# A change to a kernel

A Trainium2 kernel in Tile. Each change is traced through the code before it is run; then its result is given, and at the end why.

## The inputs

From the reference program:

~~~python
D_MODEL = 1024
BATCH = 1
SEQ = 256
DEPTH = 2
RWKV_HEADS = 8
RWKV_HEAD_DIM = 64
RWKV_WIDTH = RWKV_HEADS * RWKV_HEAD_DIM
DECAY_LORA = 64
ICLR_LORA = 64
GATE_LORA = 128
RWKV_GN_EPS = 64e-5
RWKV_COLS = 3 * RWKV_WIDTH + DECAY_LORA + ICLR_LORA + GATE_LORA
RWKV_SPLITS = (RWKV_WIDTH, 2 * RWKV_WIDTH, 3 * RWKV_WIDTH, 3 * RWKV_WIDTH + DECAY_LORA, 3 * RWKV_WIDTH + DECAY_LORA + ICLR_LORA)
NSA_Q_HEADS = 8
NSA_KV_HEADS = 2
NSA_GROUP = NSA_Q_HEADS // NSA_KV_HEADS
NSA_HEAD_DIM = 64
NSA_WIDTH = NSA_Q_HEADS * NSA_HEAD_DIM
CMP_STRIDE = 16
CMP_BLOCK = 2 * CMP_STRIDE
CMP_HIDDEN = 256
SEL_BLOCK = 64
SEL_TOPK = 16
WINDOW = 512
Q_BLOCK = 128
FORCE_SCORE = 1e4
NEG_INF = -1e30
ROPE_THETA = 500000.0
ROPE_DIM = NSA_HEAD_DIM // 4
KV_COLS = 6 * NSA_KV_HEADS * NSA_HEAD_DIM
NSA_GATE_COLS = 3 * NSA_Q_HEADS
MERGE_COLS = 2 * D_MODEL
IN_COLS = RWKV_COLS + NSA_WIDTH + KV_COLS + NSA_GATE_COLS + MERGE_COLS
N_EXPERTS = 16
N_GROUPS = 4
TOP_K = 2
D_EXPERT = 512
~~~

The reference program's inputs, by name, type and shape:

~~~text
x: float32 [1, 256, 1024]
c: float32 [1, 1024]
w_ada: float32 [2, 1024, 6144]
b_ada: float32 [2, 6144]
norm_g: float32 [2, 2, 1024]
w_in: float32 [2, 1024, 5144]
b_in: float32 [2, 5144]
rwkv_mu: float32 [2, 1792]
rwkv_w0: float32 [2, 512]
rwkv_w2: float32 [2, 64, 512]
rwkv_a0: float32 [2, 512]
rwkv_a2: float32 [2, 64, 512]
rwkv_g2: float32 [2, 128, 512]
rwkv_k_k: float32 [2, 512]
rwkv_k_a: float32 [2, 512]
rwkv_r_k: float32 [2, 8, 64]
rwkv_gn_g: float32 [2, 512]
rwkv_gn_b: float32 [2, 512]
qk_norm_g: float32 [2, 4, 64]
cmp_pos: float32 [2, 2, 32, 64]
cmp_w1: float32 [2, 2, 2048, 256]
cmp_w2: float32 [2, 2, 256, 64]
w_up_rwkv: float32 [2, 512, 1024]
w_up_nsa: float32 [2, 512, 1024]
w_out: float32 [2, 1024, 1024]
router_w: float32 [1024, 16]
router_b: float32 [16]
exp_w_gate: float32 [2, 16, 1024, 512]
exp_w_up: float32 [2, 16, 1024, 512]
exp_w_down: float32 [2, 16, 512, 1024]
~~~

## The kernel

This version passes the check below. Parts that the changes do not touch are left out, as marked.

~~~python
import itertools
import math
from contextlib import ExitStack, contextmanager
import numpy as np
import concourse.bass as bass
import concourse.tile as tile
from concourse import mybir
from concourse._compat import with_exitstack
F32 = mybir.dt.float32
F32R = mybir.dt.float32r
I32 = mybir.dt.int32
AF = mybir.ActivationFunctionType
ALU = mybir.AluOpType
AX = mybir.AxisListType
T = 256
D = 1024
L = 2
NK = D // 128
NE = 16
NPAIR = NE // 2
ORDER = (0, 1, 6, 7, 2, 3, 4, 5)
CAP = 64
LATER = 0
PW = (2,)
STEPS = "a p0 p1 a i0 a i1 k c0 a b p2 a i2 c1 h a p3 a i3 c2 a c3 a q z m4 r"
MS, MP, MQ = 0, 0, 0
XB = 4
RA_N, RB_N, RC_N = 3, 5, 6
NEG = -1e30
TINY = float(np.finfo(np.float32).tiny)
DEC = 0.5 * math.exp(-0.5)
GELU_C = math.sqrt(2.0 / math.pi)
MAGIC = float(0x5F3759DF)
V_ADA, V_NG, V_BIN, V_MU, V_W0, V_A0, V_KK, V_KA, V_RK, V_GNG, V_GNB, V_BM, V_C = (
    0, 48, 64, 78, 92, 96, 100, 104, 108, 112, 116, 120, 136)
NV = 144
C_ID, C_B64, C_TRI, C_SM, C_AM, C_CM, C_B8, C_LM = 0, 128, 256, 384, 640, 896, 1024, 1152
C_BM, C_DJ, C_IO, C_RM, C_LOW, C_COS, C_SIN, C_CC, C_CS, C_RI = (
    1536, 1552, 1560, 1816, 2072, 2088, 2104, 2120, 2128, 2136)
C_ST = 2138
NCST = 2170
R_B, R_G = 0, 1304
NR = 1304 + 256
M_WA, M_G2, M_C2, M_CP, M_WG = 0, 512, 1024, 1280, 1312
NM = 1312 + 192
def _rope(pos):
    inv = np.power(np.float32(500000.0), -np.arange(8, dtype=np.float32) * np.float32(2.0) / np.float32(16))
    ang = pos.astype(np.float32)[:, None] * inv[None, :].astype(np.float32)
    return np.cos(ang).astype(np.float32), np.sin(ang).astype(np.float32)
def _constants():
    c = np.zeros((128, NCST), np.float32)
# ... lines 52 to 81 left out
    c[:32, C_CC:C_CC + 8] = np.tile(co, (2, 1))
    c[:32, C_CS:C_CS + 8] = np.tile(si, (2, 1))
    c[:, C_ST:C_ST + 32] = (p % 32)[:, None] == np.arange(32)[None, :]
    c[:, C_RI] = p >= 31
    c[:, C_RI + 1] = 1.0
    return c
@with_exitstack
def tile_trunk(ctx: ExitStack, tc: tile.TileContext, a: dict, layers=L, dump=None):
    nc = tc.nc
    ve, ac, po, pe, sp = nc.vector, nc.scalar, nc.gpsimd, nc.tensor, nc.sync
    dump = dump or (lambda *x: None)
    cst = ctx.enter_context(tc.tile_pool(name="cst", bufs=1))
    ringa = ctx.enter_context(tc.tile_pool(name="ringa", bufs=RA_N, reuse_waits="tile"))
    ringd = ctx.enter_context(tc.tile_pool(name="ringd", bufs=1, reuse_waits="tile"))
    lay = ctx.enter_context(tc.tile_pool(name="lay", bufs=1))
    tn = ctx.enter_context(tc.tile_pool(name="tn", bufs=2))
    phase = {}
    def psum_phase(name, **bufs):
        if phase:
            phase["stack"].close()
        phase["stack"] = ExitStack()
        phase["pool"] = phase["stack"].enter_context(
            tc.tile_pool(name="ps" + name, bufs=2, space=bass.MemoryType.PSUM, reuse_waits="tile"))
        phase["bufs"] = bufs
    def ps(tag):
        return phase["pool"].tile([128, 512], F32, name="ps_" + tag, tag=tag, bufs=phase["bufs"][tag])
    C = cst.tile([128, NCST], F32, name="C")
    ac.dma_start(C[:, 0:128], a["cst"][:, 0:128])
    ident = C[:, C_ID:C_ID + 128]
    ones = cst.tile([128, 128], F32, name="ones")
    ve.memset(ones, 1.0)
    mhalf = cst.tile([128, 1], F32, name="mhalf")
    ve.memset(mhalf, -0.5)
    xT = cst.tile([128, NK, T], F32, name="xT")
    crow = cst.tile([128, D], F32, name="crow")
    rw = cst.tile([128, NK * NE + NE], F32, name="rw")
    @contextmanager
    def later(n):
        tc.cur_priority += n
        yield
        tc.cur_priority -= n
    def load(name, *idx, pool=None):
        w = (pool or ringa).tile([128, 2048], F32, name="w", tag="w")
        src = a[name]
        for i in idx:
            src = src[i]
        sp.dma_start(w, src)
        return w
    def rsqrt_n(x, n, pool, parts=128):
        it = pool.tile([128, n], I32, name="rs_i", tag=f"rs_i{n}")[:parts]
        h = pool.tile([128, n], F32, name="rs_h", tag=f"rs_h{n}")[:parts]
        t = pool.tile([128, n], F32, name="rs_t", tag=f"rs_t{n}")[:parts]
        ve.tensor_scalar(it, x.bitcast(I32), 1, None, op0=ALU.logical_shift_right)
# ... lines 135 to 137 left out
        for i in range(3):
            ve.tensor_mul(t, y, y)
            ve.tensor_mul(t, t, h)
            y2 = pool.tile([128, n], F32, name="rs_y", tag=f"rs_y{n}_{i % 2}")[:parts]
            ve.scalar_tensor_tensor(y2, t, 1.5, y, op0=ALU.add, op1=ALU.mult)
            y = y2
        return y
    def rsqrt(x, n, pool, parts=128):
        if n not in PW:
            return rsqrt_n(x, n, pool, parts)
        y = pool.tile([128, n], F32, name="rs", tag=f"rs{n}")[:parts]
        po.tensor_tensor(y, x, mhalf[:parts].to_broadcast([parts, n]), op=ALU.pow)
        return y
    def bc(ap, shape):
        return ap.to_broadcast(shape)
    def load_vec(l):
        v = lay.tile([128, NV], F32, name="vec", tag="vec", bufs=2)
        ac.dma_start(v, a["vec"][l])
        return v
    def ada_begin(v):
        cs = lay.tile([128, NK], F32, name="cs", tag="cs")
        ac.activation(cs, v[:, V_C:V_C + 8], AF.Tanh, scale=0.5)
        ve.tensor_scalar(cs, cs, 0.5, 0.5, op0=ALU.mult, op1=ALU.add)
        ve.tensor_mul(cs, cs, v[:, V_C:V_C + 8])
        return cs
    def ada_piece(l, ci, mod, v):
        for r in range(2):
            w = load("ada", l, ci, r, pool=ringd).rearrange("p (j k) -> p j k", j=2)
            for j in range(2):
                o = 4 * ci + 2 * r + j
                ve.tensor_tensor_reduce(w[:, j, :], w[:, j, :], crow, 1.0, 0.0, op0=ALU.mult, op1=ALU.add,
                                        accum_out=mod[:, o:o + 1])
        ve.tensor_add(mod[:, ci * 4:ci * 4 + 4], mod[:, ci * 4:ci * 4 + 4], v[:, V_ADA + ci * 4:V_ADA + ci * 4 + 4])
    def sumsq(p, d, sq):
        ac.activation(sq, xT[:, d, :], AF.Square)
        for tt in range(2):
            pe.matmul(p[:, tt * 128:tt * 128 + 128], lhsT=sq[:, tt * 128:tt * 128 + 128], rhs=ones,
                      start=(d == 0 and tt == 0), stop=(d == NK - 1), skip_group_check=True)
    def norm_rs(p):
        ms = tn.tile([128, 2], F32, name="ms", tag="ms")
        ve.tensor_scalar(ms, p[:, 0:256:128], 1.0 / D, 1e-6, op0=ALU.mult, op1=ALU.add)
        return rsqrt(ms, 2, tn)
    def norm_gain(v, which, mod, sc0):
        G = tn.tile([128, NK], F32, name="ng", tag="ng")
        ve.scalar_tensor_tensor(G, mod[:, sc0:sc0 + 8], 1.0, v[:, V_NG + 8 * which:V_NG + 8 * which + 8],
                                op0=ALU.add, op1=ALU.mult)
        return G
    def rs_rows(rs):
        rx = tn.tile([128, 2, 128], F32, name="rx", tag="rx", bufs=1)
        ve.tensor_copy(rx, bc(rs.unsqueeze(2), [128, 2, 128]))
        pr = ps("tr")
        for tt in range(2):
            pe.transpose(pr[:, tt * 128:tt * 128 + 128], rx[:, tt, :], ident)
        r = lay.tile([128, T], F32, name="rsb", tag="rsb")
        ac.activation(r, pr[:, 0:T], AF.Copy)
        return r
    def norm_apply(hT, pr, G, mod, sh0):
        for k in range(NK):
            h = hT[:, k, 0:T]
            ve.scalar_tensor_tensor(h, xT[:, k, :], G[:, k:k + 1], pr[:, 0:T], op0=ALU.mult, op1=ALU.mult)
            ac.activation(h, h, AF.Identity, bias=mod[:, sh0 + k:sh0 + k + 1])
    def split(hi, lo, x):
        ac.activation(hi, x, AF.Copy)
        ve.tensor_sub(lo, x, hi.bitcast(F32))
    def split_w(pool, w):
        wh, wl = [pool.tile([128, NK, 128], F32R, name=f"w2{i}", tag=f"w2{i}") for i in range(2)]
        split(wh, wl, w)
        return wh, wl
    def mm3(out, w2, x2, ks=range(NK)):
        for k in ks:
            for i, j in ((0, 0), (1, 0), (0, 1)):
                pe.matmul(out, lhsT=w2[i][:, k, :], rhs=x2[j][:, k, :], start=(k == ks[0] and not (i or j)),
                          stop=(k == ks[-1] and j == 1), skip_group_check=True)
    persist = {}
    psum_phase("A0", mm=2, tr=2, rw=2, sq=1, rc=1)
    v = load_vec(0)
    sp.dma_start(xT, a["x"])
    cs = ada_begin(v)
    pss = ps("sq")
    for k in range(NK):
        sq = tn.tile([128, T], F32, name="nt1", tag="nt1")
        sumsq(pss, k, sq)
    persist["pr"] = rs_rows(norm_rs(pss))
    mod = lay.tile([128, 48], F32, name="mod", tag="mod", bufs=2)
    with tc.tile_pool(name="start", bufs=8, reuse_waits="tile") as start:
        csx = start.tile([128, NK, 32], F32, name="csx", tag="csx", bufs=1)
        ve.tensor_copy(csx, bc(cs.unsqueeze(2), [128, NK, 32]))
        part = start.tile([128, 1], F32, name="part", tag="part", bufs=1)
        ve.memset(part, 1.0 / 32)
        for ci in range(4):
            p = ps("mm")
            for r in range(2):
                w = load("ada0", ci, r, pool=start)
                for j in range(4):
                    pe.matmul(p[32 * j:32 * j + 32, :], lhsT=csx[:, 4 * r + j], rhs=w[:, 512 * j:512 * j + 512],
                              start=(r == 0), stop=(r == 1), skip_group_check=True)
            rows_ = start.tile([128, 512], F32, name="adar", tag="adar", bufs=2)
            ac.activation(rows_, p, AF.Copy)
            p = ps("tr")
            for j in range(4):
                pe.matmul(p[:, j:j + 1], lhsT=rows_[:, 128 * j:128 * j + 128], rhs=part, start=True, stop=True)
            ve.tensor_add(mod[:, ci * 4:ci * 4 + 4], p[:, 0:4], v[:, V_ADA + ci * 4:V_ADA + ci * 4 + 4])
    persist["mod"], persist["vec"] = mod, v
    sp.dma_start(crow, a["c"].to_broadcast([128, D]))
    with tc.tile_pool(name="silu", bufs=1) as silu:
        t = silu.tile([128, D], F32, name="t")
        ac.activation(t, crow, AF.Tanh, scale=0.5)
        ve.tensor_scalar(t, t, 0.5, 0.5, op0=ALU.mult, op1=ALU.add)
        ve.tensor_mul(crow, crow, t)
    sp.dma_start(C[:, 128:], a["cst"][:, 128:])
    for l in range(layers):
        mod, v = persist["mod"], persist["vec"]
        todo = [(l, ci, mod, v) for ci in range(4, 12)]
        if l + 1 < layers:
            mod2, v2 = lay.tile([128, 48], F32, name="mod", tag="mod", bufs=2), load_vec(l + 1)
            persist["mod"], persist["vec"] = mod2, v2
            todo += [(l + 1, ci, mod2, v2) for ci in range(4)]
        hT = lay.tile([128, NK, T + 1], F32, name="hT", tag="hT")
        norm_apply(hT, persist["pr"], norm_gain(v, 0, mod, 8), mod, 0)
        dump(f"h{l}", hT[:, :, 0:T])
        P = ExitStack()
        wk = P.enter_context(tc.tile_pool(name=f"wk{l}", bufs=1, reuse_waits="tile"))
        row = wk.tile([128, NR], F32, name="row")
        mis = wk.tile([128, NM], F32, name="mis")
# ... lines 262 to 266 left out
        hv = wk.tile([128, 8], F32, name="hv")
        ve.tensor_scalar(hv, v[:, V_W0:V_W0 + 8], 0.5, None, op0=ALU.mult)
        hka = wk.tile([128, 8], F32, name="hka")
        ve.tensor_scalar(hka[:, 0:4], v[:, V_KA:V_KA + 4], 0.5, None, op0=ALU.mult)
        ve.tensor_scalar(hka[:, 4:8], v[:, V_KA:V_KA + 4], -0.5, 1.0, op0=ALU.mult, op1=ALU.add)
        omu = wk.tile([128, 28], F32, name="omu")
        ve.tensor_scalar(omu[:, 0:14], v[:, V_MU:V_MU + 14], -1.0, 1.0, op0=ALU.mult, op1=ALU.add)
        ve.tensor_mul(omu[:, 14:28], omu[:, 0:14], v[:, V_BIN:V_BIN + 14])
        hbm = wk.tile([128, 16], F32, name="hbm")
        ve.tensor_scalar(hbm, v[:, V_BM:V_BM + 16], 0.5, None, op0=ALU.mult)
        yaT = wk.tile([128, 4, T], F32, name="yaT")
        ybT = wk.tile([128, 4, T], F32, name="ybT")
        win = persist.pop("win", {})
        def wcol(ci, l=l, win=win):
            if ci not in win:
                win[ci] = load("win", l, ci).rearrange("p (k n) -> p k n", k=NK)
            return win[ci]
        NA = ExitStack()
        nka = NA.enter_context(tc.tile_pool(name=f"nka{l}", bufs=1, reuse_waits="tile", side="right"))
        RP = ExitStack()
        rk3 = RP.enter_context(tc.tile_pool(name=f"ri{l}", bufs=1, reuse_waits="tile", side="right"))
        rk2 = RP.enter_context(tc.tile_pool(name=f"rk{l}", bufs=1, reuse_waits="tile", side="right"))
        RQ = ExitStack()
        rk1 = RQ.enter_context(tc.tile_pool(name=f"rp{l}", bufs=1, reuse_waits="tile"))
        def rt(shape, name, bufs=1, dt=F32):
            return (rk3 if name in ("Xs", "TT", "Tm", "Al") else rk2).tile([128] + shape, dt, name=name, tag=name, bufs=bufs)
        def rp(shape, name, bufs=1, dt=F32):
            return rk1.tile([128] + shape, dt, name=name, tag=name, bufs=bufs)
        def proj(col, j, out):
            ci, o = col
            w = wcol(ci)
            p = ps("mm")
            for k in range(NK):
                pe.matmul(p[:, 0:T], lhsT=w[:, k, o:o + 128], rhs=hT[:, k, 0:T], start=(k == 0), stop=(k == NK - 1))
            pb = rp([T + 1], "pb", 2)
            po.memset(pb[:, 0:1], 0.0)
            ac.activation(pb[:, 1:T + 1], p[:, 0:T], AF.Identity, bias=v[:, V_BIN + j:V_BIN + j + 1])
            t = rp([T], "pbt")
            ac.activation(t, p[:, 0:T], AF.Identity, scale=omu[:, j:j + 1], bias=omu[:, 14 + j:15 + j])
            ve.scalar_tensor_tensor(out, pb[:, 0:T], v[:, V_MU + j:V_MU + j + 1], t, op0=ALU.mult, op1=ALU.add)
# ... lines 307 to 309 left out
        TL = rp([2, T], "TL")
# ... lines 311 to 317 left out
        ve.tensor_scalar(sgl, sgl, 0.5, 0.5, op0=ALU.mult, op1=ALU.add)
# ... lines 319 to 329 left out
        def prep(p):
# ... lines 331 to 348 left out
            GP = rt([4, 65], "GP", 2)
# ... lines 350 to 375 left out
            BK = rp([4, 128], "BK", 1)
# ... lines 377 to 379 left out
            AR, AT, RB = ARs[p % 2], ATs[p % 2], RBs[p % 2]
# ... lines 381 to 393 left out
            SC = rt([4, 256], "SC", 2)
# ... lines 395 to 407 left out
            UV = rt([4, 128], "UV", 2)
# ... lines 409 to 417 left out
        def inverse(p, AR, AT, RB, SC, UV, bkt, GP, gT, bon):
# ... lines 419 to 428 left out
            AB = rt([8, 4, 8], "AB", 1)
            ac.activation(AB.rearrange("p s c t -> p (s c t)"), pab[:, 0:256], AF.Copy)
            X = rt([4, 8], "X", 2)
# ... lines 432 to 436 left out
            TT = rt([4, 128], "TT", 2)
# ... lines 438 to 444 left out
            for li in range(3):
# ... lines 446 to 456 left out
                if li < 2:
                    Tm, TTn = rt([4, 128], "Tm", 2), rt([4, 128], "TT", 2)
                    ve.tensor_sub(TTn, TT, p24)
                    TT = TTn
# ... lines 461 to 469 left out
        def chain(p, TTd, AR, AT, RB, SC, UV, bkt, GP, gT, bon):
            S = None
            pRY, pUS = ps("sq"), ps("rc")
            pR, pY = pRY[:, 0:256], pRY[:, 256:512]
            for c in range(4):
# ... lines 475 to 501 left out
                if c:
                    pe.matmul(pY[:, c * 64:c * 64 + 64], lhsT=AR[:, c, 128:256], rhs=S, start=False, stop=True,
                              skip_group_check=True)
                if c < 3:
                    S = Sn
            pY4 = pY.rearrange("p (c i) -> p c i", c=4)
            mean = rt([4], "mean")
            ve.tensor_reduce(mean, pY4, axis=AX.X, op=ALU.add)
            ve.tensor_scalar(mean, mean, 1.0 / 64, None, op0=ALU.mult)
            yc = rt([8, 32], "adx", 1).rearrange("p (c x) n -> p c (x n)", c=4)
# ... lines 512 to 514 left out
            var = rt([4], "var")
            ve.tensor_reduce(var, ysq, axis=AX.X, op=ALU.add)
            ve.tensor_scalar(var, var, 1.0 / 64, 64e-5, op0=ALU.mult, op1=ALU.add)
            rstd = rsqrt(var, 4, tn)
# ... lines 519 to 529 left out
            po.tensor_mul(yaT[:, p, :], yt, gT)
        def ada_step():
            if todo:
                ada_piece(*todo.pop(0))
        merged = iter(range(16))
        def merges(n, h2=None):
            for j in itertools.islice(merged, n):
                w = wcol(12 + j // 2)
                p = ps("sq" if h2 and j % 3 == 2 else "mm")
                o = 128 * (j % 2)
                if h2:
                    mm3(p[:, 0:T], split_w(wsp, w[:, :, o:o + 128]), h2)
                else:
                    for k in range(NK):
                        pe.matmul(p[:, 0:T], lhsT=w[:, k, o:o + 128], rhs=hT[:, k, 0:T], start=(k == 0), stop=(k == NK - 1))
                ac.activation(mth[:, j, :], p[:, 0:T], AF.Tanh, scale=0.5, bias=hbm[:, j:j + 1])
        def nt(shape, name, bufs=1, dt=F32, pool=None):
            return (pool or nka).tile([128] + shape, dt, name=name, tag=name, bufs=bufs)
        QK = nt([2, 12, 64], "QK")
        KC = nt([2, 256], "KC")
        VS = nt([2, 2, 128], "VS")
        GT = nt([2, 24], "GT")
        def tok(tt, w, n, p, po_):
            for k in range(NK):
                pe.matmul(p[:, po_:po_ + n], lhsT=hT[:, k, tt * 128:tt * 128 + 128], rhs=w[:, k, 0:n],
                          start=(k == 0), stop=(k == NK - 1), skip_group_check=True)
        def rows2(o, n):
            return row[:, o:o + n].unsqueeze(1).to_broadcast([128, 2, n])
        hh = nt([128], "hh")
        blks = []
        qT = nt([4, T], "qT")
        KCZ = nt([2, 32], "KCZ")
        VC = nt([4, 64], "VC")
        gv = row[:, R_G:R_G + 256].rearrange("p (i d) -> p i d", i=4)
        def rms_rope(x, parts, n, gains, cosv, sinv, name):
            sq = nt([n, 64], name + "sq")[:parts]
            po.tensor_mul(sq, x, x)
# ... lines 567 to 582 left out
        def compressed():
            p = ps("mm")
            for tt in range(2):
                tok(tt, wcol(7), 256, p, 256 * tt)
            ve.tensor_add(KC, p.rearrange("p (a n) -> p a n", a=2), rows2(R_B, 256))
            p = ps("mm")
            for tt in range(2):
                tok(tt, wgt, 24, p, 24 * tt)
            ve.tensor_add(GT, p[:, 0:48].rearrange("p (a n) -> p a n", a=2), rows2(R_B + 1280, 24))
            ac.activation(GT, GT, AF.Tanh, scale=0.5)
            ve.tensor_scalar(GT, GT, 0.5, 0.5, op0=ALU.mult, op1=ALU.add)
# ... lines 594 to 614 left out
                p = ps("mm")
# ... lines 616 to 622 left out
                p = ps("mm")
# ... lines 624 to 631 left out
                ph = ps("mm")
# ... lines 633 to 685 left out
        for step in STEPS.split():
# ... lines 687 to 689 left out
            elif step[0] == "p":
# ... lines 691 to 695 left out
                if n == 3:
                    RQ.close()
                    mg = P.enter_context(tc.tile_pool(name=f"mg{l}", bufs=1, reuse_waits="tile"))
                    mth = mg.tile([128, 16, T], F32, name="mth")
# ... lines 700 to 719 left out
        HS = ExitStack()
        wsp = HS.enter_context(tc.tile_pool(name=f"wsp{l}", bufs=2, reuse_waits="tile"))
        hsp = HS.enter_context(tc.tile_pool(name=f"hsp{l}", bufs=1, reuse_waits="tile"))
        h2 = [hsp.tile([128, NK, T], F32R, name=f"h2{i}") for i in range(2)]
        for k in range(NK):
            split(h2[0][:, k, :], h2[1][:, k, :], hT[:, k, 0:T])
        NP = ExitStack()
        nkb = NP.enter_context(tc.tile_pool(name=f"nkb{l}", bufs=1, reuse_waits="tile", side="right"))
        def nt(shape, name, bufs=1, dt=F32):
            return nkb.tile([128] + shape, dt, name=name, tag=name, bufs=bufs)
        merges(MQ, h2)
        KZ = nt([2, 2, 2, T], "KZ")
# ... lines 732 to 767 left out
        for g in range(2):
            E = []
            for qt in range(2):
                n = 128 * (qt + 1)
                S_ = nt([4, 2, n], f"S{qt}", 2)
# ... lines 773 to 797 left out
            for hp in range(2):
# ... lines 799 to 801 left out
                for i in range(2):
                    r = 2 * hp + i
                    PT = nt([2, 384], "PT", 2)
# ... lines 805 to 831 left out
        E_ = ExitStack()
        ringb = E_.enter_context(tc.tile_pool(name=f"ringb{l}", bufs=RB_N, reuse_waits="tile", side="right"))
        bg = E_.enter_context(tc.tile_pool(name=f"bg{l}", bufs=1, reuse_waits="tile", side="right"))
        U = ExitStack()
        wsp = U.enter_context(tc.tile_pool(name=f"wsu{l}", bufs=2, reuse_waits="tile", side="right"))
        mm_ = U.enter_context(tc.tile_pool(name=f"mm{l}", bufs=1, reuse_waits="tile", side="right"))
        mx_ = P.enter_context(tc.tile_pool(name=f"mx{l}", bufs=1, reuse_waits="tile"))
        y2, m2 = [[p_.tile([128, NK, T], F32R, name=f"{n}2{i}") for i in range(2)] for n, p_ in (("y", mx_), ("m", mm_))]
        gmh = tn.tile([128, NK], F32, name="gmh", tag="gmh")
# ... lines 841 to 844 left out
        loaded = {}
        slots = []
        def fetch(upto):
            while len(loaded) < min(upto, len(chunks)):
                i = len(loaded)
                c = chunks[i]
                loaded[c] = load("exp", l, *c, pool=slots[i % len(slots)])
# ... lines 852 to 854 left out
        for j in range(NK):
            p = ps("mm")
            w2 = [wsp.tile([128, NK, 128], F32R, name=f"w2{i}", tag=f"w2{i}") for i in range(2)]
# ... lines 858 to 861 left out
            m1, m = [mx_.tile([128, T], F32, name=f"m{i}", tag=f"m{i}", bufs=2) for i in range(2)]
# ... lines 863 to 867 left out
        ringc = E_.enter_context(tc.tile_pool(name=f"ringc{l}", bufs=RC_N, reuse_waits="tile"))
        slots += [ringa] * RA_N + [ringd] + [ringc] * RC_N + [ringb] * RB_N
        nring = len(slots)
        fetch(nring)
        G2 = lay.tile([128, NK], F32, name="G2", tag="G2")
        ve.scalar_tensor_tensor(G2, mod[:, 32:40], 1.0, v[:, V_NG + 8:V_NG + 16], op0=ALU.add, op1=ALU.mult)
        rwg = tn.tile([128, NK, NE], F32, name="rwg", tag="rwg", bufs=1)
        ve.tensor_mul(rwg, rw[:, 0:NK * NE].rearrange("p (k e) -> p k e", e=NE), bc(G2.unsqueeze(2), [128, NK, NE]))
        ht = bg.tile([128, 2, D], F32, name="ht", tag="ht")
# ... lines 877 to 880 left out
        ss = tn.tile([128, 2, 4], F32, name="ss", tag="ss")
        for d in range(NK):
            w = wo[d // 2]
            p = ps("mm")
# ... lines 885 to 888 left out
            if d % 2:
# ... lines 890 to 894 left out
                for tt in range(2):
                    ac.activation(tn.tile([128, T], F32, name="nt1", tag="nt1"), p[:, tt * 256:tt * 256 + 256], AF.Square,
# ... lines 897 to 900 left out
        mo = E_.enter_context(tc.tile_pool(name=f"mo{l}", bufs=1, reuse_waits="tile"))
        def mt(shape, name, bufs=1, dt=F32):
            return mo.tile([128] + shape, dt, name=name, tag=name, bufs=bufs)
        gfh = mt([NK], "gfh")
        ve.tensor_scalar(gfh, mod[:, 40:48], 0.5, None, op0=ALU.mult)
        ms = tn.tile([128, 2], F32, name="ms", tag="ms")
        ve.tensor_reduce(ms, ss, axis=AX.X, op=ALU.add)
        ve.tensor_scalar(ms, ms, 1.0 / D, 1e-6, op0=ALU.mult, op1=ALU.add)
        rs = rsqrt(ms, 2, tn)
        hs = mt([512], "hs")
        lg = hs[:, 0:384]
        ve.tensor_copy(lg[0:16, 0:T], pL[0:16, 0:T])
        ve.tensor_copy(lg[0:16, T:384], pL[0:16, T:T + 1].to_broadcast([16, 128]))
        pl = ps("tr")
        for i in range(3):
            pe.transpose(pl[:, 16 * i:16 * i + 16], lg[0:16, 128 * i:128 * i + 128], ident[0:16, 0:16])
        lb = mt([16], "lb")
        ac.activation(lb, pl[:, 32:48], AF.Copy)
        sco = mt([2, 16], "sco")
        for tt in range(2):
            ve.scalar_tensor_tensor(sco[:, tt], pl[:, 16 * tt:16 * tt + 16], rs[:, tt:tt + 1], lb, op0=ALU.mult, op1=ALU.add)
        ac.activation(sco, sco, AF.Tanh, scale=0.5)
        ve.tensor_scalar(sco, sco, 0.5, 0.5, op0=ALU.mult, op1=ALU.add)
        ssc = mt([2, 16], "ssc")
        ve.tensor_add(ssc, sco, rw[:, 128:144].unsqueeze(1).to_broadcast([128, 2, 16]))
        g8 = ssc.rearrange("p a (g i) -> p (a g) i", i=4)
        pr6 = mt([8, 6], "pr6")
        ve.tensor_add(pr6[:, :, 0:3], g8[:, :, 0:3], g8[:, :, 1:4])
        ve.tensor_add(pr6[:, :, 3:5], g8[:, :, 0:2], g8[:, :, 2:4])
        ve.tensor_add(pr6[:, :, 5:6], g8[:, :, 0:1], g8[:, :, 3:4])
        gs = mt([2, 4], "gs")
        ve.tensor_reduce(gs.rearrange("p a g -> p (a g)"), pr6, axis=AX.X, op=ALU.max)
        def ranks(x, m, name):
            xi, xj = x.unsqueeze(3).to_broadcast([128, m, 4, 4]), x.unsqueeze(2).to_broadcast([128, m, 4, 4])
            gt, eq = mt([m, 4, 4], name + "gt"), mt([m, 4, 4], name + "eq")
            ve.tensor_tensor(gt, xj, xi, op=ALU.is_gt)
            ve.tensor_tensor(eq, xj, xi, op=ALU.is_equal)
            low = C[:, C_LOW:C_LOW + 16].rearrange("p (i j) -> p i j", i=4).unsqueeze(1).to_broadcast([128, m, 4, 4])
            ve.tensor_mul(eq, eq, low)
            ve.tensor_add(gt, gt, eq)
            r = mt([m, 4], name + "rk")
            ve.tensor_reduce(r, gt, axis=AX.X, op=ALU.add)
            return r
        gr = ranks(gs, 2, "g")
        ve.tensor_scalar(gr, gr, 0.0, None, op0=ALU.is_equal)
        er = ranks(g8, 8, "e")
        sel = mt([2, 16], "sel")
        s8 = sel.rearrange("p a (g i) -> p (a g) i", i=4)
        ve.tensor_scalar(s8, er, 1.5, None, op0=ALU.is_lt)
        ve.tensor_mul(s8, s8, gr.rearrange("p a g -> p (a g)").unsqueeze(2).to_broadcast([128, 8, 4]))
        wt = mt([2, 16], "wt")
        ve.tensor_mul(wt, sco, sel)
        wsum = mt([2], "wsum")
        ve.tensor_reduce(wsum, wt, axis=AX.X, op=ALU.add)
        ve.reciprocal(wsum, wsum)
        ve.tensor_mul(wt, wt, wsum.unsqueeze(2).to_broadcast([128, 2, 16]))
        hth = mt([2, D], "hth", dt=F32R)
        htl = lay.tile([128, NK, T + 1], F32R, name="htl", tag="hT").rearrange("p k t -> p (k t)")[:, 0:2 * D].rearrange(
            "p (a n) -> p a n", a=2)
        for tt in range(2):
# ... lines 961 to 965 left out
        tri = C[:, C_TRI:C_TRI + 128]
        pe.matmul(pC[:, 0:32], lhsT=tri, rhs=sel.rearrange("p a e -> p (a e)"), start=True, stop=False, skip_group_check=True)
        pe.matmul(pC[:, 16:32], lhsT=ones, rhs=sel[:, 0, :], start=False, stop=True, skip_group_check=True)
        both = mt([16], "both")
        ve.tensor_add(both, sel[:, 0, :], sel[:, 1, :])
        pe.matmul(pC[:, 32:48], lhsT=ones, rhs=both, start=True, stop=True, skip_group_check=True)
        rkp = mt([2, 16], "rkp")
        ve.scalar_tensor_tensor(rkp, pC[:, 0:32].rearrange("p (a e) -> p a e", a=2), 1.0, sel, op0=ALU.add, op1=ALU.mult)
        ve.tensor_scalar(rkp, rkp, -1.0, None, op0=ALU.add)
        cmx = mt([8], "cmx")
        ve.tensor_reduce(cmx, pC[:, 32:48].rearrange("p (q e) -> p q e", e=2), axis=AX.X, op=ALU.max)
        cni = mt([24], "cni", dt=I32)
        ve.tensor_copy(cni[:, 0:16], pC[:, 32:48])
        ve.tensor_copy(cni[:, 16:24], cmx)
        cnt = [nc.values_load(cni[0:1, 16 + q:17 + q], min_val=0, max_val=T) for q in range(NPAIR)]
        psum_phase(f"M{l}", mm=4, tr=2, rw=2)
        OH, OW = mt([2, 256], "OH", dt=F32R), mt([2, 2, 64], "OW")
        ohTs, ohTx = [mt([T], f"ohT{i}", dt=F32R) for i in range(2)], mt([2, T], "ohTx", dt=F32R)
        sws = [mt([1], f"sw{i}") for i in range(3)]
        hsTs = [mt([4, 128], "hsT"), mt([4, 64], "hsTx0"), mt([4, 64], "hsTx1")]
        yh, yl = mt([D], "yh", dt=F32R), mt([D], "yl", dt=F32R)
        xeA = mt([NK, T], "xeA")
        xeB = bg.tile([128, 2, D], F32, name="xeB", tag="ht").rearrange("p a n -> p (a n)").rearrange("p (k t) -> p k t", k=NK)
        xes = [xeA, xeB]
        iota = C[:, C_IO:C_IO + 256]
        def gather(xe):
            for kq in range(4):
                p = ps("rw")
                for k in range(2):
                    kk_ = 2 * kq + k
                    for i, h in enumerate((hth, htl)):
                        for tt in range(2):
                            pe.matmul(p[:, k * 256:k * 256 + 256], lhsT=h[:, tt, kk_ * 128:kk_ * 128 + 128], rhs=OH[:, tt],
                                      start=(i == 0 and tt == 0), stop=(i == 1 and tt == 1), skip_group_check=True)
                for k in range(2):
                    kk_ = 2 * kq + k
                    ac.activation(xe[:, kk_, 0:T], p[:, k * 256:k * 256 + 256], AF.Identity, scale=G2[:, kk_:kk_ + 1],
                                  bias=mod[:, 24 + kk_:25 + kk_])
        def gather4(e0, xe):
            for tt in range(2):
                ve.tensor_tensor(OH[:, tt].rearrange("p (e s) -> p e s", e=4),
                                 iota[:, 0:64].unsqueeze(1).to_broadcast([128, 4, 64]),
                                 rkp[:, tt, e0:e0 + 4].unsqueeze(2).to_broadcast([128, 4, 64]), op=ALU.is_equal)
            gather(xe)
        def places(cols, sw, put):
            for tt in range(2):
                for i, (e, s0) in enumerate(cols):
                    ve.tensor_scalar(OW[:, tt, i], iota[:, s0:s0 + 64], rkp[:, tt, e:e + 1], wt[:, tt, e:e + 1],
                                     op0=ALU.is_equal, op1=ALU.mult)
            pw = ps("tr")
            for tt in range(2):
                pe.transpose(pw[:, tt * 128:tt * 128 + 128], OW[:, tt].rearrange("p e s -> p (e s)"), ident)
            ve.tensor_reduce(sw, pw[:, 0:T], axis=AX.X, op=ALU.add)
            for out, sl in put:
                ve.tensor_scalar(out, pw[sl, 0:T], 0.0, None, op0=ALU.is_gt)
        def gated(p_g, p_u, sw, parts):
            h = hs[0:parts]
            ac.activation(h, p_g, AF.Tanh, scale=0.5)
            ve.scalar_tensor_tensor(h, h, 1.0, p_g, op0=ALU.add, op1=ALU.mult)
            ve.scalar_tensor_tensor(h, p_u, sw[0:parts], h, op0=ALU.mult, op1=ALU.mult)
            p = ps("tr")
            for f in range(4):
                pe.transpose(p[:, f * parts:f * parts + parts], h[:, f * 128:f * 128 + 128], ident[0:parts, 0:parts])
            hsT = hsTs[parts == 64]
            ac.activation(hsT.rearrange("p f s -> p (f s)"), p[:, 0:4 * parts], AF.Copy)
            return hsT
        def split_y(p, o):
            split(yh[:, o:o + 512], yl[:, o:o + 512], p)
        def scatter(cols, pss=None):
            for dj in range(0, NK, 2):
                p = ps("rw")
                for i in range(2):
                    o, ohT = cols[dj + i]
                    for j, y in enumerate((yh, yl)):
                        pe.matmul(p[:, i * 256:i * 256 + 256], lhsT=y[:, o:o + 128], rhs=ohT, start=(j == 0), stop=(j == 1),
                                  skip_group_check=True)
                for i in range(2):
                    d = dj + i
                    ve.scalar_tensor_tensor(xT[:, d, :], p[:, i * 256:i * 256 + 256], gfh[:, d:d + 1], xT[:, d, :],
                                            op0=ALU.mult, op1=ALU.add)
                    if pss is not None:
                        sumsq(pss, d, tn.tile([128, T], F32, name="nt1", tag="nt1"))
        def hidden(i):
            e0, xe = 2 * ORDER[i], xes[(i // 2) % 2]
            pg, pu = ps("mm"), ps("mm")
            for m, p in ((0, pg), (1, pu)):
                for k in range(NK):
                    for e in range(2):
                        w = loaded[e0 + e, m, k // 4].rearrange("p (k n) -> p k n", k=4)
                        o = 128 * (i % 2) + 64 * e
                        pe.matmul(p[64 * e:64 * e + 64, :], lhsT=xe[:, k, o:o + 64], rhs=w[:, k % 4, :],
                                  start=(k == 0), stop=(k == NK - 1), skip_group_check=True)
            return gated(pg, pu, sws[i % 2], 128)
        def down(i, hsT):
            e0 = 2 * ORDER[i]
            p2 = [ps("mm"), ps("mm")]
            for f in range(4):
                for n in range(2):
                    for e in range(2):
                        w = loaded[e0 + e, 2, f // 2].rearrange("p (k n) -> p k n", k=2)
                        pe.matmul(p2[n][64 * e:64 * e + 64, :], lhsT=hsT[:, f, 64 * e:64 * e + 64],
                                  rhs=w[:, f % 2, n * 512:n * 512 + 512], start=(f == 0), stop=(f == 3), skip_group_check=True)
            for n in range(2):
                split_y(p2[n], 512 * n)
        def extra(i, xe, again=False):
            for e in (2 * ORDER[i], 2 * ORDER[i] + 1):
                n = nc.values_load(cni[0:1, e:e + 1], min_val=0, max_val=T)
                with tc.If(n > CAP):
                    wl = {(m, r): load("exp", l, e, m, r, pool=ringb if m or r else ringc) if again else
                          loaded[e, m, r] for m in range(3) for r in range(2)}
                    for tt in range(2):
                        ve.tensor_scalar(OH[:, tt], iota, rkp[:, tt, e:e + 1], None, op0=ALU.is_equal)
                    gather(xe)
                    def block(b):
                        po.memset(ohTx.bitcast(F32), 0.0)
                        lo, hi = slice(0, 64), slice(64, 128)
                        places(((e, 64 * b), (e, 64 * b)), sws[2], ((ohTx[lo, 0], lo), (ohTx[hi, 1], hi)))
                        p = ps("mm")
                        for k in range(NK):
                            for m in range(2):
                                w = wl[m, k // 4].rearrange("p (k n) -> p k n", k=4)
                                pe.matmul(p[64 * m:64 * m + 64, :], lhsT=xe[:, k, 64 * b:64 * b + 64], rhs=w[:, k % 4, :],
                                          start=(k == 0), stop=(k == NK - 1), skip_group_check=True)
                        hsT = gated(p[0:64], p[64:128], sws[2], 64)
                        p = ps("mm")
                        for f in range(4):
                            w = wl[2, f // 2].rearrange("p (k n) -> p k n", k=2)
                            for m in range(2):
                                pe.matmul(p[64 * m:64 * m + 64, :], lhsT=hsT[:, f, :], rhs=w[:, f % 2, 512 * m:512 * m + 512],
                                          start=(f == 0), stop=(f == 3), skip_group_check=True)
                        split_y(p, 0)
                        scatter([(128 * (d % 4), ohTx[:, d // 4]) for d in range(NK)])
                    block(1)
                    with tc.If(n > 2 * CAP):
                        block(2)
                        block(3)
        def prepare(i):
            q = ORDER[i]
            places(((2 * q, 0), (2 * q + 1, 0)), sws[i % 2], ((ohTs[i % 2], slice(0, 128)),))
        gather4(2 * ORDER[0], xes[0])
        prepare(0)
        for i in range(NPAIR):
            last = i == NPAIR - 1
            other = xes[1 - (i // 2) % 2]
            hsT = hidden(i)
            fetch(12 * i + nring + 8 * (i == 0))
            if last and l + 1 < layers:
                persist["win"] = {ci: load("win", l + 1, ci).rearrange("p (k n) -> p k n", k=NK) for ci in range(RA_N)}
            if i:
                with tc.If(cnt[ORDER[i]] > CAP):
                    extra(i, other)
            if last:
                with tc.If(cnt[ORDER[0]] > CAP):
                    extra(0, other, again=True)
            fetch(12 * i + 8 + nring)
            down(i, hsT)
            fetch(12 * i + 12 + nring)
            if not last:
                if i % 2:
                    gather4(2 * ORDER[i + 1], other)
                prepare(i + 1)
            cols = [(128 * d, ohTs[i % 2]) for d in range(NK)]
            if last and l + 1 < layers:
                pss = ps("mm")
                scatter(cols, pss)
                persist["pr"] = rs_rows(norm_rs(pss))
            else:
                scatter(cols)
        E_.close()
        if l + 1 < layers:
            psum_phase(f"A{l + 1}", mm=2, tr=2, rw=2, sq=1, rc=1)
        dump(f"xo{l}", xT)
    sp.dma_start(a["out"], xT)
    phase["stack"].close()
def _layout(inp):
# ... lines 1141 to 1143 left out
    def col(v, n):
        return v.reshape(n, 128).T
    vec, rows, mis, win, cmpw, up, out = [], [], [], [], [], [], []
    for l in range(L):
# ... lines 1148 to 1161 left out
        win.append(np.concatenate(cols, axis=1).reshape(NK, 128, 20, 256).transpose(2, 1, 0, 3).reshape(20, 128, 2048))
# ... lines 1163 to 1184 left out
def kernel(**inputs):
# ... lines 1186 to 1189 left out
    a = {k[3:]: nc.dram_tensor(k, v.shape, mybir.dt.from_np(v.dtype), kind="ExternalInput").ap() for k, v in arrays.items()}
    w_out = a.pop("out")
    a["wout"] = w_out
    a["out"] = nc.dram_tensor("y", (128, NK, T), F32, kind="ExternalOutput").ap()
# ... lines 1194 to 1199 left out
~~~

## The check

Each version is built for the chip and then run in the instruction-level simulator with its race detector on. The run must end, and the outputs must be finite and agree with the reference within bounds. A version can fail by a data race, a semaphore race, a deadlock, NaN or inf, wrong values, a read of memory that it has not written, or a refusal by the build. The simulator fills memory that was never written with NaN and refuses most reads of bytes that still belong to an earlier tile. Tile gives a tile its slot at its first write; tiles of one tag take their slots in the order in which the code first writes them, while other ready work may be reordered; a deadlock over slots is found when the kernel is built. The race detector takes semaphore waits and drains, with what follows from them, as order. Queue order serves between TensorE's matmuls and transposes, except in the row-tile case below; on another engine it does not order a compute instruction's write after an earlier compute instruction's read, whatever the distance. It also counts as data races, when nothing orders them, two engines on one PSUM bank and 32-partition quadrant, reads included; two matmuls from different row tiles of one tiling mode into one bank and quadrant; and two Pool instructions in which different Q7 cores both read or both write the same 16 partitions, the cores being counted from each operand's start partition. A wait on an engine's compute instruction covers its earlier compute instructions. Most reads of SBUF or PSUM bytes last written under another tensor's name are refused, padding included.

## Change 1, to the kernel above

~~~diff
--- before.py
+++ after.py
@@ -25,7 +25,7 @@
 STEPS = "a p0 p1 a i0 a i1 k c0 a b p2 a i2 c1 h a p3 a i3 c2 a c3 a q z m4 r"
 MS, MP, MQ = 0, 0, 0
 XB = 4
-RA_N, RB_N, RC_N = 3, 5, 6
+RA_N, RB_N, RC_N = 3, 5, 7
 NEG = -1e30
 TINY = float(np.finfo(np.float32).tiny)
 DEC = 0.5 * math.exp(-0.5)
@@ -113,7 +113,6 @@
     mhalf = cst.tile([128, 1], F32, name="mhalf")
     ve.memset(mhalf, -0.5)
     xT = cst.tile([128, NK, T], F32, name="xT")
-    crow = cst.tile([128, D], F32, name="crow")
     rw = cst.tile([128, NK * NE + NE], F32, name="rw")
     @contextmanager
     def later(n):
@@ -160,7 +159,7 @@
         ve.tensor_scalar(cs, cs, 0.5, 0.5, op0=ALU.mult, op1=ALU.add)
         ve.tensor_mul(cs, cs, v[:, V_C:V_C + 8])
         return cs
-    def ada_piece(l, ci, mod, v):
+    def ada_piece(l, ci, mod, v, crow):
         for r in range(2):
             w = load("ada", l, ci, r, pool=ringd).rearrange("p (j k) -> p j k", j=2)
             for j in range(2):
@@ -238,15 +237,17 @@
                 pe.matmul(p[:, j:j + 1], lhsT=rows_[:, 128 * j:128 * j + 128], rhs=part, start=True, stop=True)
             ve.tensor_add(mod[:, ci * 4:ci * 4 + 4], p[:, 0:4], v[:, V_ADA + ci * 4:V_ADA + ci * 4 + 4])
     persist["mod"], persist["vec"] = mod, v
-    sp.dma_start(crow, a["c"].to_broadcast([128, D]))
-    with tc.tile_pool(name="silu", bufs=1) as silu:
-        t = silu.tile([128, D], F32, name="t")
+    def load_crow():
+        crow = lay.tile([128, D], F32, name="crow", tag="crow")
+        sp.dma_start(crow, a["c"].to_broadcast([128, D]))
+        t = ringd.tile([128, 2048], F32, name="w", tag="w")[:, 0:D]
         ac.activation(t, crow, AF.Tanh, scale=0.5)
-        ve.tensor_scalar(t, t, 0.5, 0.5, op0=ALU.mult, op1=ALU.add)
-        ve.tensor_mul(crow, crow, t)
-    sp.dma_start(C[:, 128:], a["cst"][:, 128:])
+        po.tensor_scalar(t, t, 0.5, 0.5, op0=ALU.mult, op1=ALU.add)
+        po.tensor_mul(crow, crow, t)
+        return crow
     for l in range(layers):
         mod, v = persist["mod"], persist["vec"]
+        crow = load_crow()
         todo = [(l, ci, mod, v) for ci in range(4, 12)]
         if l + 1 < layers:
             mod2, v2 = lay.tile([128, 48], F32, name="mod", tag="mod", bufs=2), load_vec(l + 1)
@@ -530,7 +531,7 @@
             po.tensor_mul(yaT[:, p, :], yt, gT)
         def ada_step():
             if todo:
-                ada_piece(*todo.pop(0))
+                ada_piece(*todo.pop(0), crow)
         merged = iter(range(16))
         def merges(n, h2=None):
             for j in itertools.islice(merged, n):
@@ -930,9 +931,12 @@
         ve.tensor_add(pr6[:, :, 5:6], g8[:, :, 0:1], g8[:, :, 3:4])
         gs = mt([2, 4], "gs")
         ve.tensor_reduce(gs.rearrange("p a g -> p (a g)"), pr6, axis=AX.X, op=ALU.max)
+        hsTs = [mt([4, 128], "hsT"), mt([4, 64], "hsTx0"), mt([4, 64], "hsTx1")]
+        scr = hsTs[0].rearrange("p f s -> p (f s)")
         def ranks(x, m, name):
             xi, xj = x.unsqueeze(3).to_broadcast([128, m, 4, 4]), x.unsqueeze(2).to_broadcast([128, m, 4, 4])
-            gt, eq = mt([m, 4, 4], name + "gt"), mt([m, 4, 4], name + "eq")
+            o = 32 * (m - 2)
+            gt, eq = [scr[:, o + i * 16 * m:o + (i + 1) * 16 * m].rearrange("p (m i j) -> p m i j", m=m, i=4) for i in range(2)]
             ve.tensor_tensor(gt, xj, xi, op=ALU.is_gt)
             ve.tensor_tensor(eq, xj, xi, op=ALU.is_equal)
             low = C[:, C_LOW:C_LOW + 16].rearrange("p (i j) -> p i j", i=4).unsqueeze(1).to_broadcast([128, m, 4, 4])
@@ -982,8 +986,7 @@
         OH, OW = mt([2, 256], "OH", dt=F32R), mt([2, 2, 64], "OW")
         ohTs, ohTx = [mt([T], f"ohT{i}", dt=F32R) for i in range(2)], mt([2, T], "ohTx", dt=F32R)
         sws = [mt([1], f"sw{i}") for i in range(3)]
-        hsTs = [mt([4, 128], "hsT"), mt([4, 64], "hsTx0"), mt([4, 64], "hsTx1")]
-        yh, yl = mt([D], "yh", dt=F32R), mt([D], "yl", dt=F32R)
+        yh, yl = lay.tile([128, D], F32R, name="yh", tag="crow"), mt([D], "yl", dt=F32R)
         xeA = mt([NK, T], "xeA")
         xeB = bg.tile([128, 2, D], F32, name="xeB", tag="ht").rearrange("p a n -> p (a n)").rearrange("p (k t) -> p k t", k=NK)
         xes = [xeA, xeB]
@@ -1015,10 +1018,11 @@
             pw = ps("tr")
             for tt in range(2):
                 pe.transpose(pw[:, tt * 128:tt * 128 + 128], OW[:, tt].rearrange("p e s -> p (e s)"), ident)
-            ve.tensor_reduce(sw, pw[:, 0:T], axis=AX.X, op=ALU.add)
+            if sw is not None:
+                ve.tensor_reduce(sw, pw[:, 0:T], axis=AX.X, op=ALU.add)
             for out, sl in put:
                 ve.tensor_scalar(out, pw[sl, 0:T], 0.0, None, op0=ALU.is_gt)
-        def gated(p_g, p_u, sw, parts):
+        def gated(p_g, p_u, sw, parts, hsT):
             h = hs[0:parts]
             ac.activation(h, p_g, AF.Tanh, scale=0.5)
             ve.scalar_tensor_tensor(h, h, 1.0, p_g, op0=ALU.add, op1=ALU.mult)
@@ -1026,9 +1030,7 @@
             p = ps("tr")
             for f in range(4):
                 pe.transpose(p[:, f * parts:f * parts + parts], h[:, f * 128:f * 128 + 128], ident[0:parts, 0:parts])
-            hsT = hsTs[parts == 64]
             ac.activation(hsT.rearrange("p f s -> p (f s)"), p[:, 0:4 * parts], AF.Copy)
-            return hsT
         def split_y(p, o):
             split(yh[:, o:o + 512], yl[:, o:o + 512], p)
         def scatter(cols, pss=None):
@@ -1055,7 +1057,8 @@
                         o = 128 * (i % 2) + 64 * e
                         pe.matmul(p[64 * e:64 * e + 64, :], lhsT=xe[:, k, o:o + 64], rhs=w[:, k % 4, :],
                                   start=(k == 0), stop=(k == NK - 1), skip_group_check=True)
-            return gated(pg, pu, sws[i % 2], 128)
+            gated(pg, pu, sws[i % 2], 128, hsTs[0])
+            return hsTs[0]
         def down(i, hsT):
             e0 = 2 * ORDER[i]
             p2 = [ps("mm"), ps("mm")]
@@ -1067,38 +1070,46 @@
                                   rhs=w[:, f % 2, n * 512:n * 512 + 512], start=(f == 0), stop=(f == 3), skip_group_check=True)
             for n in range(2):
                 split_y(p2[n], 512 * n)
-        def extra(i, xe, again=False):
-            for e in (2 * ORDER[i], 2 * ORDER[i] + 1):
-                n = nc.values_load(cni[0:1, e:e + 1], min_val=0, max_val=T)
-                with tc.If(n > CAP):
-                    wl = {(m, r): load("exp", l, e, m, r, pool=ringb if m or r else ringc) if again else
-                          loaded[e, m, r] for m in range(3) for r in range(2)}
-                    for tt in range(2):
-                        ve.tensor_scalar(OH[:, tt], iota, rkp[:, tt, e:e + 1], None, op0=ALU.is_equal)
-                    gather(xe)
-                    def block(b):
-                        po.memset(ohTx.bitcast(F32), 0.0)
-                        lo, hi = slice(0, 64), slice(64, 128)
-                        places(((e, 64 * b), (e, 64 * b)), sws[2], ((ohTx[lo, 0], lo), (ohTx[hi, 1], hi)))
-                        p = ps("mm")
-                        for k in range(NK):
-                            for m in range(2):
-                                w = wl[m, k // 4].rearrange("p (k n) -> p k n", k=4)
-                                pe.matmul(p[64 * m:64 * m + 64, :], lhsT=xe[:, k, 64 * b:64 * b + 64], rhs=w[:, k % 4, :],
-                                          start=(k == 0), stop=(k == NK - 1), skip_group_check=True)
-                        hsT = gated(p[0:64], p[64:128], sws[2], 64)
-                        p = ps("mm")
-                        for f in range(4):
-                            w = wl[2, f // 2].rearrange("p (k n) -> p k n", k=2)
-                            for m in range(2):
-                                pe.matmul(p[64 * m:64 * m + 64, :], lhsT=hsT[:, f, :], rhs=w[:, f % 2, 512 * m:512 * m + 512],
-                                          start=(f == 0), stop=(f == 3), skip_group_check=True)
-                        split_y(p, 0)
-                        scatter([(128 * (d % 4), ohTx[:, d // 4]) for d in range(NK)])
-                    block(1)
-                    with tc.If(n > 2 * CAP):
-                        block(2)
-                        block(3)
+        lo, hi = slice(0, 64), slice(64, 128)
+        def block_hidden(e, b, wl, xe, hsT):
+            places(((e, 64 * b), (e, 64 * b)), sws[2], ())
+            p = ps("mm")
+            for k in range(NK):
+                for m in range(2):
+                    w = wl[m, k // 4].rearrange("p (k n) -> p k n", k=4)
+                    pe.matmul(p[64 * m:64 * m + 64, :], lhsT=xe[:, k, 64 * b:64 * b + 64], rhs=w[:, k % 4, :],
+                              start=(k == 0), stop=(k == NK - 1), skip_group_check=True)
+            gated(p[0:64], p[64:128], sws[2], 64, hsT)
+        def block_down(e, b, wl, hsT):
+            po.memset(ohTx.bitcast(F32), 0.0)
+            places(((e, 64 * b), (e, 64 * b)), None, ((ohTx[lo, 0], lo), (ohTx[hi, 1], hi)))
+            p = ps("mm")
+            for f in range(4):
+                w = wl[2, f // 2].rearrange("p (k n) -> p k n", k=2)
+                for m in range(2):
+                    pe.matmul(p[64 * m:64 * m + 64, :], lhsT=hsT[:, f, :], rhs=w[:, f % 2, 512 * m:512 * m + 512],
+                              start=(f == 0), stop=(f == 3), skip_group_check=True)
+            split_y(p, 0)
+            scatter([(128 * (d % 4), ohTx[:, d // 4]) for d in range(NK)])
+        def extra(i, xe, part, again=False):
+            with tc.If(cnt[ORDER[i]] > CAP):
+                for j in range(2):
+                    e = 2 * ORDER[i] + j
+                    n = nc.values_load(cni[0:1, e:e + 1], min_val=0, max_val=T)
+                    with tc.If(n > CAP):
+                        wl = {(m, r): load("exp", l, e, m, r, pool=ringb if m or r else ringc) if again else loaded[e, m, r]
+                              for m in range(3) for r in range(2)}
+                        if part == 0 or again:
+                            for tt in range(2):
+                                ve.tensor_scalar(OH[:, tt], iota, rkp[:, tt, e:e + 1], None, op0=ALU.is_equal)
+                            gather(xe)
+                            with tc.If(n > 2 * CAP):
+                                for b in (2, 3):
+                                    block_hidden(e, b, wl, xe, hsTs[1 + j])
+                                    block_down(e, b, wl, hsTs[1 + j])
+                            block_hidden(e, 1, wl, xe, hsTs[1 + j])
+                        if part == 1 or again:
+                            block_down(e, 1, wl, hsTs[1 + j])
         def prepare(i):
             q = ORDER[i]
             places(((2 * q, 0), (2 * q + 1, 0)), sws[i % 2], ((ohTs[i % 2], slice(0, 128)),))
@@ -1112,12 +1123,11 @@
             if last and l + 1 < layers:
                 persist["win"] = {ci: load("win", l + 1, ci).rearrange("p (k n) -> p k n", k=NK) for ci in range(RA_N)}
             if i:
-                with tc.If(cnt[ORDER[i]] > CAP):
-                    extra(i, other)
+                extra(i, other, 0)
+                fetch(12 * i + 8 + nring)
+                extra(i, other, 1)
             if last:
-                with tc.If(cnt[ORDER[0]] > CAP):
-                    extra(0, other, again=True)
-            fetch(12 * i + 8 + nring)
+                extra(0, other, 0, again=True)
             down(i, hsT)
             fetch(12 * i + 12 + nring)
             if not last:
~~~

### Trace

1. The hunks in order.
 - `RA_N, RB_N, RC_N = 3, 5, 7`: `ringc` gets a seventh 8 KiB slot, so `nring` changes.
 - `crow` leaves `cst`. `ada_piece` takes it as an argument.
 - `load_crow` replaces the start-up code. It uses `lay` tag `crow`, a `ringd` tile for the tanh, and two Pool instructions. The lines it replaces include `sp.dma_start(C[:, 128:], a["cst"][:, 128:])`.
 - `crow = load_crow()` runs per layer, and `ada_step` passes it on.
 - `hsTs` is created earlier, and `ranks` uses `hsTs[0]` as scratch.
 - `yh` shares tag `crow` in `lay`.
 - `places` accepts `sw` None, and `gated` takes `hsT`.
 - `extra` is split into two parts around a `fetch`, with `block_hidden` and `block_down`.

2. `crow`, with one buffer in `lay`. Per layer the first writes under the tag are `sp.dma_start(crow, ...)` and then `split` into `yh`. Both are 4 KiB, F32 and F32R. The last readers of `crow` are the `ada_piece` reductions, called from `ada_step` in the attention part, before the experts. Layer 1's `crow` waits for the scatters that read layer 0's `yh`, and those precede it in the code. No cycle appears here.

3. `t = ringd.tile(...)[:, 0:D]`. It is written by `ac.activation`, rewritten by `po.tensor_scalar`, and read by `po.tensor_mul(crow, crow, t)`. All operands are SBUF tiles over 128 partitions from partition 0, so each Q7 core keeps its own 16 partitions. GpSimd has SBUF access and PSUM is not touched. Next under that tag come the `ada` loads, which wait for the release of `t`. At layer 1, `t` waits for layer 0's last expert chunk in `ringd`, consumed within layer 0. Closed by the code order.

4. Scratch in `ranks`. For m = 2, o = 0: elements 0..31 and 32..63. For m = 8, o = 192: 192..319 and 320..447. The tile holds 512. The regions are disjoint, and each is written by `is_gt` or `is_equal` before it is read. The later `hsT` write by ScalarE follows the reductions under Tile's tracking. Closed.

5. `places` and the blocks. `block_hidden` passes `sws[2]` and an empty `put`, so the reduction writes `sws[2]`, which `gated` reads with `sw[0:parts]`, parts = 64. `block_down` clears `ohTx`, then fills `ohTx[lo, 0]` and `ohTx[hi, 1]`. `hsTs[1 + j]` gives indices 1 and 2, both [128, 4, 64]. Written in part 0 and read in part 1, under the same `cnt` and `n` conditions, so the write has run whenever the read does. For experts beyond 128 tokens, blocks 2 and 3 run wholly before block 1's hidden half, so `hsTs[1 + j]` finally holds block 1.

6. The moved `fetch`. The order within `chunks` is set in left-out lines (841 to 844). It can be inferred from the passing code: there `fetch(12 * i + 8 + nring)` stands before `down(i, hsT)`, and replaces chunks up to 12i+7. `down` reads `loaded[e0 + e, 2, f // 2]` for both experts. If a matrix-2 chunk were among the first eight, the middle trips would overwrite something still to be read. So chunks 12i..12i+7 are matrices 0 and 1, and 12i+8..12i+11 are matrix 2 of both experts. Part 1 of `extra` reads only `wl[2, ...]`, so the fetch between the parts releases only finished chunks.

7. Ring slots with the new count: `slots += [ringa] * RA_N + [ringd] + [ringc] * RC_N + [ringb] * RB_N`. Indices 0..2 are `ringa`, 3 is `ringd`, 4..10 `ringc`, 11..15 `ringb`, and `nring` = 16. Before the first trip: `fetch(16)` loads chunks 0..15, with 11..15 in `ringb`. Middle trip i = 3: chunks 36..47, with 43..47 in `ringb`. Last trip i = 7: chunks 84..95. 84 mod 16 = 4, so 84..90 are in `ringc` and 91..95 fill all five `ringb` slots.

8. Do those slots meet `extra(0, other, 0, again=True)`? It loads with `load("exp", l, e, m, r, pool=ringb if m or r else ringc)`: six chunks per expert, one from `ringc` and five from `ringb`, all built into `wl` before the compute. Five `ringb` tiles are needed, and the pool has exactly five slots. Chunk 91 is a matrix-1 chunk, free after `hidden(7)` and `extra(7, ...)`. Chunks 92..95 are the matrix-2 chunks of pair 7, which `down(7, hsT)` reads. In the code `down(i, hsT)` stands after the `again` call.

9. The same sum with the old count: `nring` = 15, `ringb` at indices 10..14. Chunks 84..95 mod 15 are 9, 10..14, 0..5. So `ringb` held 85..89, matrices 0 and 1 only, released by `hidden(7)` and `extra`. Matrix-2 chunks 92..95 sat in slots 2, 3, 4, 5, that is `ringa`, `ringd`, `ringc`, `ringc`. The old count therefore satisfied the `again` loads, and the new one moves four held chunks into the pool they need. (`ringa` gets the next `win` loads and does not matter to this.)

10. Could `down(7)` be scheduled ahead of the `If`? Its `ps("mm")` tiles come after the block's `ps("mm")` tiles in the code, and tiles of one tag are first written in code order. Block 1's `p` must thus be written before `p2`. Those writes need `wl`, `wl` needs `ringb` slots, the slots need `down(7)`, and `down(7)` needs its `mm` tiles after the block's. The cycle closes. The `If` is built whether or not its branch would be taken, so the input data does not rescue it.

11. The removed constants load. The only remaining printed write of `C` is `ac.dma_start(C[:, 0:128], a["cst"][:, 0:128])`. `C[:, C_LOW:C_LOW + 16]`, `C[:, C_TRI:...]` and `C[:, C_IO:...]` are read at columns 2072, 256 and 1560. No printed or added line writes those; an unseen line would have had to load them a second time in the passing version. This would be met as unwritten memory, but only in the run.

12. Space: `ringc` +8 KiB; `yh` −4 KiB in `mo`, `ranks` scratch −1280 bytes, `crow` only moves. The total cannot be formed from the printed lines.

13. Weighing. The slot cycle of steps 8 and 10 exists on every schedule and is found when the kernel is built, ahead of the unwritten constants of step 11, which need a run. A space refusal cannot be excluded but nothing printed shows one. Forecast: the build should report a deadlock over `ringb` slots.

Verdict before the run: it deadlocks (chance of passing: 2 in 100).

### Result

The version deadlocked.

~~~text
DeadlockException: Deadlock detected!
Tile w_9566 (needed by I-9548, BassTileConditionalBlock from kernel.py::1095) is waiting for a slot of tag 'w' (without tag= or offset=, a tile's tag is its name) of pool 'ringb0' (bufs=5); only 4 of that tag's slots are held (by w_8649, w_8651, w_8653, w_8655), but this control-flow block can't start until as many are free as its body uses.
Tile crow_10297 (needed by I-10298, InstDMACopy from kernel.py::242) is waiting for a slot of tag 'crow' (without tag= or offset=, a tile's tag is its name) of pool 'lay' (bufs=1); all of that tag's slots are held by yh_3850.
Tile w_10580 (needed by I-10581, InstDMACopy from kernel.py::127) is waiting for a slot of tag 'w' (without tag= or offset=, a tile's tag is its name) of pool 'ringa' (bufs=3); all of that tag's slots are held by w_8888, w_8890, w_8892.
If the tiles on a line above must be live at the same time, raise bufs= for their tag or give some of them another tag.
  line 1204, in kernel: with tile.TileContext(nc) as tc:
~~~

## Trying a fix

Steps 8 and 10 found it: the `ringb0` line's w_8649, w_8651, w_8653 and w_8655 are chunks 92 to 95, so one of five slots is free. `crow_10297` and `w_10580` wait downstream. Step 11's dropped constants load needs mending too.

~~~diff
--- before.py
+++ after.py
@@ -246,4 +246,5 @@
         po.tensor_mul(crow, crow, t)
         return crow
+    sp.dma_start(C[:, 128:], a["cst"][:, 128:])
     for l in range(layers):
         mod, v = persist["mod"], persist["vec"]
@@ -1098,5 +1099,5 @@
                     n = nc.values_load(cni[0:1, e:e + 1], min_val=0, max_val=T)
                     with tc.If(n > CAP):
-                        wl = {(m, r): load("exp", l, e, m, r, pool=ringb if m or r else ringc) if again else loaded[e, m, r]
+                        wl = {(m, r): load("exp", l, e, m, r, pool=ringc) if again else loaded[e, m, r]
                               for m in range(3) for r in range(2)}
                         if part == 0 or again:
~~~

Each expert in the `again` body now needs six of `ringc`'s seven slots. Those hold chunks 84 to 90, matrices 0 and 1, released by `hidden(7)` and part 0 of `extra(7)`, before the `again` block. Chunks 92 to 95 may stay in `ringb` for `down(7)`. Each expert's six loads can reuse slots the previous expert releases. Restoring the load writes the constants. No space is added; the main risk is another fault of the large change, hidden until the run. Chance of passing: 82 in 100.

The patched version passed the check.

The run confirms that the patched version passes the build and the simulator; it was not run on a chip. The patch cures the slot cycle by sending each expert's six `again` loads to `ringc`, whose seven slots suffice, and keeps `RC_N` at 7. It gives up only the use of `ringb` for those loads. The restored `C[:, 128:]` load was not tested alone, and the order of `chunks` stays inferred, since the lines that set it are left out.

## Why change 1 failed

The deciding rule is in the message: a control-flow block whose tiles of a tag hold no slots yet cannot start until as many slots of that tag are free as its body uses. Tiles that later code still has to read count against the block when that code cannot run before it, and here the check's rule on first writes under tag `mm` keeps `down` behind it. Before the change, the 15-slot map left in `ringb` no chunk that `down(7, hsT)` still had to read.

The second fault was hidden by the first: columns of `C` past 127 must be written before they are read, and no printed line of the failing version does so. The simulator fills unwritten memory with NaN.

On a chip. The build stops while the instructions are being ordered, so no program exists and nothing reaches a chip.

The trace in hindsight. Steps 8 and 10 decided it, and they hold; steps 7 and 9 supply the slot numbers. Step 6 inferred the order of `chunks`, whose lines are left out; the count of held tiles and the pass agree with it. Its argument is false, though: a matrix-2 chunk among the first eight would not be overwritten in the middle trips, because the new load waits until Tile releases the old tile after its last read. The place of the earlier `fetch` therefore does not prove the order.

Step 11's missing `C[:, 128:]` load was never met in a run, since the build stopped first; the patched version restores it together with the other edit, so its effect alone is not shown. Step 12's open doubt about space is settled by the patched version, which keeps the same pools and tiles.

To carry over. When a ring's slot count changes, redo the chunk-to-slot map for each trip in which a conditional block takes slots of that ring. Check that the block can find as many free slots of the tag as its body takes, counting as held the tiles whose remaining readers cannot run before the block.
